# Low-half computation of the turned attention output split anew between Vector and GpSimd, with the start-up loads merged and reordered

A Trainium2 kernel in raw Bass, reviewed for correctness before it was run.

## The reference

~~~python
import math
import jax, jax.numpy as jnp
from jax import lax
import numpy as np
D_MODEL = 2048
BATCH = 1
SEQ = 256
DEPTH = 2
N_MIXERS = 2
A_HEAD_DIM = 128
A_HEADS = D_MODEL // (2 * A_HEAD_DIM)
A_V_DIM = 2 * A_HEAD_DIM
A_QK = A_HEADS * 2 * A_HEAD_DIM
A_WIDTH = A_HEADS * A_V_DIM
A_IN = 2 * A_QK + 2 * A_WIDTH
B_GROUPS = ((128, 1), (512, 4), (2048, 16))
B_HEAD_DIM = 128
B_HEADS = D_MODEL // B_HEAD_DIM
B_WIDTH = B_HEADS * B_HEAD_DIM
B_IN = 3 * len(B_GROUPS) * B_WIDTH + B_WIDTH
Q_BLOCK = 128
RMS_EPS = 1e-6
kernel_name = "hybrid_diffattn_dilated_gated"
def rms_norm(x, g):
    xf = x.astype(jnp.float32)
    y = xf * lax.rsqrt(jnp.mean(xf * xf, axis=-1, keepdims=True) + RMS_EPS)
    return (y * g.astype(jnp.float32)).astype(x.dtype)
def alibi_slopes(n):
    return jnp.exp2(-8.0 * (jnp.arange(n, dtype=jnp.float32) + 1.0) / n)
def lambda_init_fn(layer_idx):
    return 0.8 - 0.6 * math.exp(-0.3 * layer_idx)
def diff_attention(q1, q2, k1, k2, v, lam):
    b, s, h, d = q1.shape
    nblk = s // Q_BLOCK
    slopes = alibi_slopes(h)
    kpos = jnp.arange(s)
    scale = d ** -0.5
    def one_block(args):
        qa, qb, i = args
        qpos = i * Q_BLOCK + jnp.arange(Q_BLOCK)
        dist = qpos[:, None] - kpos[None, :]
        bias = -slopes[:, None, None] * dist.astype(jnp.float32)
        causal = dist >= 0
        s1 = jnp.einsum('bqhd,bshd->bhqs', qa, k1).astype(jnp.float32) * scale + bias
        s2 = jnp.einsum('bqhd,bshd->bhqs', qb, k2).astype(jnp.float32) * scale + bias
        p1 = jax.nn.softmax(jnp.where(causal, s1, -jnp.inf), axis=-1)
        p2 = jax.nn.softmax(jnp.where(causal, s2, -jnp.inf), axis=-1)
        p = (p1 - lam * p2).astype(v.dtype)
        return jnp.einsum('bhqs,bshe->bqhe', p, v)
    def to_blocks(t):
        return t.reshape(b, nblk, Q_BLOCK, h, d).transpose(1, 0, 2, 3, 4)
    out = lax.map(one_block, (to_blocks(q1), to_blocks(q2), jnp.arange(nblk)))
    return out.transpose(1, 0, 2, 3, 4).reshape(b, s, h, 2 * d)
def dilated_group(q, k, v, window, dilation, slopes):
    b, s, h, dh = q.shape
    w = window // dilation
    L = s // dilation
    nblk = -(-L // w)
    Lp = nblk * w
    scale = dh ** -0.5
    def split(t):
        t = t.reshape(b, L, dilation, h, dh).transpose(0, 2, 1, 3, 4)
        return jnp.pad(t, ((0, 0), (0, 0), (0, Lp - L), (0, 0), (0, 0)))
    def band(t):
        tb = t.reshape(b, dilation, nblk, w, h, dh)
        prev = jnp.pad(tb, ((0, 0), (0, 0), (1, 0), (0, 0), (0, 0), (0, 0)))[:, :, :-1]
        return jnp.concatenate([prev, tb], axis=3)
    qb = split(q).reshape(b, dilation, nblk, w, h, dh)
    kb = band(split(k))
    vb = band(split(v))
    rel = (jnp.arange(w)[:, None] + w) - jnp.arange(2 * w)[None, :]
    key_sub = jnp.arange(nblk)[:, None] * w - w + jnp.arange(2 * w)[None, :]
    valid = ((rel >= 0) & (rel <= w))[None] & (key_sub >= 0)[:, None, :]
    bias = -slopes[:, None, None] * (rel * dilation).astype(jnp.float32)
    sc = jnp.einsum('brnqhd,brnkhd->brnhqk', qb, kb).astype(jnp.float32) * scale + bias
    sc = jnp.where(valid[:, None], sc, -jnp.inf)
    m = jnp.max(sc, axis=-1, keepdims=True)
    p = jnp.exp(sc - m)
    den = jnp.sum(p, axis=-1, keepdims=True)
    out = jnp.einsum('brnhqk,brnkhd->brnqhd', (p / den).astype(v.dtype), vb)
    lse = (m + jnp.log(den))[..., 0]
    out = out.reshape(b, dilation, Lp, h, dh)[:, :, :L].transpose(0, 2, 1, 3, 4).reshape(b, s, h, dh)
    lse = lse.transpose(0, 1, 2, 4, 3).reshape(b, dilation, Lp, h)[:, :, :L]
    lse = lse.transpose(0, 2, 1, 3).reshape(b, s, h)
    return out, lse
def mixer_a(hn, w_in, lam_q1, lam_k1, lam_q2, lam_k2, subln, w_out, lam_init):
    b, s, _ = hn.shape
    proj = hn @ w_in
    q, k, v, z = jnp.split(proj, [A_QK, 2 * A_QK, 2 * A_QK + A_WIDTH], axis=-1)
    q = q.reshape(b, s, A_HEADS, 2, A_HEAD_DIM)
    k = k.reshape(b, s, A_HEADS, 2, A_HEAD_DIM)
    v = v.reshape(b, s, A_HEADS, A_V_DIM)
    f32 = jnp.float32
    lam = (jnp.exp(jnp.sum(lam_q1.astype(f32) * lam_k1.astype(f32)))
           - jnp.exp(jnp.sum(lam_q2.astype(f32) * lam_k2.astype(f32))) + lam_init)
    o = diff_attention(q[:, :, :, 0], q[:, :, :, 1], k[:, :, :, 0], k[:, :, :, 1], v, lam)
    o = rms_norm(o, subln) * (1.0 - lam_init)
    o = o.reshape(b, s, A_WIDTH) * jax.nn.silu(z)
    return o @ w_out
def mixer_b(hn, w_in, w_out):
    b, s, _ = hn.shape
    n_g = len(B_GROUPS)
    proj = hn @ w_in
    qkv = proj[..., :3 * n_g * B_WIDTH].reshape(b, s, n_g, 3, B_HEADS, B_HEAD_DIM)
    z = proj[..., 3 * n_g * B_WIDTH:]
    slopes = alibi_slopes(B_HEADS)
    outs, lses = [], []
    for g, (window, dil) in enumerate(B_GROUPS):
        o, l = dilated_group(qkv[:, :, g, 0], qkv[:, :, g, 1], qkv[:, :, g, 2], window, dil, slopes)
        outs.append(o)
        lses.append(l)
    alpha = jax.nn.softmax(jnp.stack(lses, axis=0), axis=0)
    o = jnp.sum(alpha[..., None].astype(hn.dtype) * jnp.stack(outs, axis=0), axis=0)
    o = o.reshape(b, s, B_WIDTH) * jax.nn.silu(z)
    return o @ w_out
def setup_inputs(seed: int = 0) -> dict:
    key = jax.random.key(seed)
    ks = jax.random.split(key, 13)
    n_a = (DEPTH + 1) // 2
    n_b = DEPTH // 2
    nrm = jax.random.normal
    f32 = jnp.float32
    return {
        "x": nrm(ks[0], (BATCH, SEQ, D_MODEL), f32),
        "norm_a": 1.0 + 0.1 * nrm(ks[1], (n_a, D_MODEL), f32),
        "w_in_a": nrm(ks[2], (n_a, D_MODEL, A_IN), f32) * D_MODEL ** -0.5,
        "lam_q1": 0.1 * nrm(ks[3], (n_a, A_HEAD_DIM), f32),
        "lam_k1": 0.1 * nrm(ks[4], (n_a, A_HEAD_DIM), f32),
        "lam_q2": 0.1 * nrm(ks[5], (n_a, A_HEAD_DIM), f32),
        "lam_k2": 0.1 * nrm(ks[6], (n_a, A_HEAD_DIM), f32),
        "subln_a": 1.0 + 0.1 * nrm(ks[7], (n_a, A_V_DIM), f32),
        "w_out_a": nrm(ks[8], (n_a, A_WIDTH, D_MODEL), f32) * A_WIDTH ** -0.5,
        "norm_b": 1.0 + 0.1 * nrm(ks[9], (n_b, D_MODEL), f32),
        "w_in_b": nrm(ks[10], (n_b, D_MODEL, B_IN), f32) * D_MODEL ** -0.5,
        "w_out_b": nrm(ks[11], (n_b, B_WIDTH, D_MODEL), f32) * B_WIDTH ** -0.5,
        "norm_f": 1.0 + 0.1 * nrm(ks[12], (D_MODEL,), f32),
    }
def reference(x, norm_a, w_in_a, lam_q1, lam_k1, lam_q2, lam_k2, subln_a, w_out_a,
              norm_b, w_in_b, w_out_b, norm_f):
    h = x
    for i in range(DEPTH):
        j = i // N_MIXERS
        if i % N_MIXERS == 0:
            y = mixer_a(rms_norm(h, norm_a[j]), w_in_a[j], lam_q1[j], lam_k1[j], lam_q2[j],
                        lam_k2[j], subln_a[j], w_out_a[j], lambda_init_fn(i))
        else:
            y = mixer_b(rms_norm(h, norm_b[j]), w_in_b[j], w_out_b[j])
        h = h + y
    return rms_norm(h, norm_f)
_drawn_inputs = setup_inputs
def setup_inputs(seed=0):
    import zlib
    import numpy as np
    out = dict(_drawn_inputs(seed))
    spreads = {}
    factors = {'lam_q1': 2.953}
    for name, (base, spread) in spreads.items():
        noise = np.random.default_rng([zlib.crc32(name.encode()), seed]).standard_normal(out[name].shape)
        drawn = base * np.exp(spread * noise) if base else spread * noise
        out[name] = __import__('jax').numpy.asarray(drawn.astype(out[name].dtype))
    for name, factor in factors.items():
        out[name] = (out[name] * factor).astype(out[name].dtype)
    return out
~~~

## The kernel before

This version passed the check below.

Parts that the change does not touch are left out, as marked.

~~~python
from contextlib import ExitStack
import math
import numpy as np
import concourse.bass as bass
from concourse import mybir
from concourse.alu_op_type import AluOpType as ALU
F32 = mybir.dt.float32
F32R = mybir.dt.float32r
ACT = mybir.ActivationFunctionType
AX = mybir.AxisListType
P = 128
D_MODEL = 2048
SEQ = 256
TOK = SEQ // P
KT = D_MODEL // P
COLS = 512
PIECE_KT = 2
PIECES = KT // PIECE_KT
RING = 4
OUT_CHUNKS = D_MODEL // COLS
HEAD = 128
SCALE = HEAD ** -0.5
RMS_EPS = 1e-6
A_HEADS = 8
A_VDIM = 256
A_ITER = 4
A_CHUNKS = 4
B_HEADS = 16
B_GROUPS = ((128, 1), (512, 4), (2048, 16))
NG = len(B_GROUPS)
B_ITER = 4
B_CHUNKS = 3 * NG + 1
B_HPI = B_HEADS // B_ITER
SPAN = P + SEQ
B_WIDTHS = tuple(SEQ if dilation % TOK else P for _, dilation in B_GROUPS)
B_STARTS = tuple(sum(B_WIDTHS[:g]) for g in range(NG))
B_SPAN = sum(B_WIDTHS)
DIST_STARTS = [SPAN + TOK * a for a in B_STARTS]
LAM_INIT = 0.8 - 0.6 * math.exp(0.0)
MASKED = -1.0e30
HALVES = (slice(0, COLS // 2), slice(COLS // 2, COLS))
LAST_PARTS = ((0, slice(0, COLS)), (1, HALVES[0]), (1, HALVES[1]))
SQ_COLS = OUT_CHUNKS + 1
SQ_NORM = TOK * SQ_COLS
ROUNDS_A = A_CHUNKS * PIECES // RING
ROUNDS_B = B_CHUNKS * PIECES // RING
ROUNDS_OUT = OUT_CHUNKS * PIECES // RING
OUT_A = A_ITER * ROUNDS_A
LAYER_B = OUT_A + ROUNDS_OUT
OUT_B = LAYER_B + B_ITER * ROUNDS_B
ALL_PIECES = (OUT_B + ROUNDS_OUT) * RING
POOL_SLOT = RING - 1
A_TR, B_TR = 6, 4 * NG + TOK * B_HPI
A_NAT, B_NAT = 3, 3 * NG
A_QK, B_QK = 4, NG * B_HPI
A_PV, B_PV = 2, B_HPI
A_STEPS, B_STEPS = 10, 9
X_BANKS = 6
PIECE_BEFORE_X = {4: 0, 5: 1, 6: 2}
P_TURNS = {(7, 5): 0, (7, 6): 1, (7, 7): 2, (8, 1): 3}
FIRST_TURNS = 2
FIRST_TURNS_SLOT = 6
LATER_TURNS = PIECES - FIRST_TURNS
O_TURNS = {0: (2,), 1: (3,), 2: (4,), 3: (5,), 4: (6,), 6: (7,)}
STORES = ((1, 0), (0, 0), (1, 1), (1, 2), (0, 1), (1, 3), (0, 2), (0, 3))
DVE_STORES = ((1, 0), (1, 1), (1, 2), (1, 3), (0, 3))
class Links:
    def __init__(self, eng, sem):
        self.eng, self.sem, self.n, self.base = eng, sem, 0, 0
    def link(self, ins):
        self.n += 1
        ins.then_inc(self.sem, 1)
        self.eng.wait_ge(self.sem, self.base + self.n)
def hybrid(nc, x, w_in_a, w_out_a, w_in_b, w_out_b, norm_a, norm_b, norm_f, subln, lams, dist,
           slopes, ident, out):
    with ExitStack() as ctx:
        def sem(name):
            return ctx.enter_context(nc.semaphore(name))
        start = (nc.sbuf_base + 31) // 32 * 32
        total = [0]
        places = []
        def place(name, shape, dt, at=None):
            size = 4 * int(np.prod(shape[1:]))
            offset = total[0] if at is None else at
            if at is None:
                total[0] += (size + 31) // 32 * 32
# ... lines 87 to 91 left out
        first = total[0]
        place("xa_hi", [P, KT, SEQ], F32R)
        place("xa_lo", [P, KT, SEQ], F32R)
        place("oa_hi", [P, KT, SEQ], F32R, first)
        place("oa_lo", [P, KT, SEQ], F32R, first + 4 * KT * SEQ)
        after = place("ob_nat", [P, TOK, D_MODEL], F32, first)
        place("v_b", [P, NG, TOK, COLS], F32, after)
        second = total[0]
        place("xb_hi", [P, KT, SEQ], F32R)
        place("xb_lo", [P, KT, SEQ], F32R)
        place("ob_hi", [P, KT, SEQ], F32R, second)
        place("ob_lo", [P, KT, SEQ], F32R, second + 4 * KT * SEQ)
        after = place("oa_nat", [P, TOK, D_MODEL], F32, second)
        after = place("v_a", [P, 1, TOK, COLS], F32, after)
# ... lines 106 to 112 left out
        place("t_b", [P, B_HPI, TOK, B_SPAN], F32)
        place("pt_b", [P, B_HPI, TOK, B_SPAN], F32)
        place("pt_a", [P, 2, SPAN], F32, third)
        after = place("normf_sb", [P, D_MODEL], F32, third)
        place("final", [P, TOK, D_MODEL], F32, after)
        place("og", [P, TOK, COLS], F32)
        place("e", [P, TOK, COLS], F32)
        place("squares", [P, TOK, COLS], F32)
        place("dist_sb", [P, SPAN + TOK * B_SPAN], F32)
        place("ident_sb", [P, P], F32)
        place("slopes_sb", [P, A_HEADS + B_HEADS], F32)
        place("norm_a_sb", [P, KT], F32)
        place("norm_b_sb", [P, KT], F32)
        place("subln_sb", [P, A_VDIM], F32)
        place("lams_sb", [P, 4, HEAD], F32)
        place("lam_prod", [P, 2, HEAD], F32)
        place("lam", [P, 8], F32)
        place("nm", [P, 2, 4], F32)
        place("den", [P, 2, 4], F32)
        place("rden", [P, 2, 4], F32)
        place("ssq", [P, TOK, SQ_COLS], F32)
# ... lines 134 to 136 left out
        place("rstd_nat", [P, TOK], F32)
        place("nrstd", [P, 2, TOK], F32)
        place("rstd2", [P, 2, TOK], F32)
        place("consts", [P, 5, 8], F32)
        ctx.enter_context(nc.sbuf_tensor("arena", [P, total[0] // 4 + 8], F32))
        sb = {name: nc.alloc_sbuf_tensor_at(name, shape, dt, offset=start + offset)
              for name, shape, dt, offset in places}
        raw, w_hi, w_lo, h, nat = (sb[n] for n in ("raw", "w_hi", "w_lo", "h", "nat"))
        q_t, k_t, og, e = (sb[n] for n in ("q_t", "k_t", "og", "e"))
        squares, dist_sb, ident_sb, slopes_sb = (
            sb[n] for n in ("squares", "dist_sb", "ident_sb", "slopes_sb"))
        lam, nm, den, rden, ssq, ssq2, ms, rstd, rstd_nat, nrstd, rstd2, consts = (
            sb[n] for n in ("lam", "nm", "den", "rden", "ssq", "ssq2", "ms", "rstd",
                            "rstd_nat", "nrstd",
                            "rstd2", "consts"))
        t_a, p_a, pt_a, t_b, pt_b = (sb[n] for n in ("t_a", "p_a", "pt_a", "t_b", "pt_b"))
        proj = ctx.enter_context(nc.psum_tensor("proj", [P, 2, TOK, COLS], F32))
        turned = ctx.enter_context(nc.psum_tensor("turned", [P, 2, COLS], F32))
        score = ctx.enter_context(nc.psum_tensor("score", [P, 2, COLS], F32))
        landed = [sem(f"landed{s}") for s in range(RING)]
        x_landed = [sem(f"x_landed{c}") for c in range(OUT_CHUNKS)]
        first_landed = sem("first_landed")
        const_landed = sem("const_landed")
        normf_landed = sem("normf_landed")
        hi_done = sem("hi_done")
        lo_done = [sem(f"lo_done{s}") for s in range(RING)]
        pe_used = sem("pe_used")
        xt_turned = sem("xt_turned")
        xt_hi = sem("xt_hi")
        xt_lo = sem("xt_lo")
        ot_turned = sem("ot_turned")
        ot_hi = sem("ot_hi")
        first_lo = sem("first_lo")
        ot_lo = sem("ot_lo")
        tr_turned = sem("tr_turned")
        tr_copied = sem("tr_copied")
        nat_ready = sem("nat_ready")
        qk_done = sem("qk_done")
        t_ready = sem("t_ready")
        max_ready = sem("max_ready")
        exp_done = sem("exp_done")
        p_ready = sem("p_ready")
        pv_done = sem("pv_done")
# ... lines 180 to 208 left out
        V_B, Z_B = 2 * NG, B_CHUNKS - 1
# ... lines 210 to 226 left out
        def lo_part(eng, r0, n):
            s = n % RING
            eng.wait_ge(hi_done, r0 * RING + (n + 1))
            eng.tensor_tensor(w_lo[:, s], raw[:, s], w_hi[:, s], ALU.subtract
                              ).then_inc(lo_done[s], 1)
        block = ctx.enter_context(nc.Block())
        @block.sync
        def _(sp):
            def piece(view, col, r0, c, j):
                s, n = j % RING, c * PIECES + j
                if not isinstance(r0, int) or r0 + n // RING > 0:
                    sp.wait_ge(lo_done[s], r0 + n // RING)
                sp.dma_start(raw[:, s].rearrange("p (t n) -> p t n", t=PIECE_KT),
                             view[:, PIECE_KT * j:PIECE_KT * (j + 1), col]
                             ).then_inc(landed[s], 16)
            def columns(start):
                return bass.ds(start, COLS)
            for c in range(OUT_CHUNKS):
                if c >= 2:
                    piece(w_a, slice(0, COLS), 0, 0, c - 2)
                sp.dma_start(h[:, :, COLS * c:COLS * (c + 1)],
                             x_v[:, :, COLS * c:COLS * (c + 1)]).then_inc(x_landed[c], 16)
            for j in range(2, RING):
                piece(w_a, slice(0, COLS), 0, 0, j)
            for to, of in ((sb["norm_b_sb"][:, :], norm_b), (slopes_sb[:, :], slopes),
                           (sb["subln_sb"][:, :], subln),
                           (sb["lams_sb"][:, :, :].rearrange("p a b -> p (a b)"), lams),
                           (dist_sb[:, :], dist)):
                sp.dma_start(to, of).then_inc(const_landed, 16)
            for c in range(A_CHUNKS):
                for j in range(PIECES):
                    if c * PIECES + j >= RING:
                        piece(w_a, slice(c * D_MODEL, c * D_MODEL + COLS), 0, c, j)
            with sp.Fori(1, A_ITER) as i:
                for c in range(A_CHUNKS):
                    for j in range(PIECES):
                        piece(w_a, columns(i * COLS + c * D_MODEL), i * ROUNDS_A, c, j)
            for c in range(OUT_CHUNKS):
                for j in range(PIECES):
                    piece(wo_a, slice(c * COLS, c * COLS + COLS), OUT_A, c, j)
            with sp.Fori(0, B_ITER) as i:
                for c in range(B_CHUNKS):
                    for j in range(PIECES):
                        piece(w_b, columns(i * COLS + b_first[c]), i * ROUNDS_B + LAYER_B, c, j)
            sp.wait_ge(tr_copied, A_ITER * A_TR + B_ITER * B_TR)
            sp.dma_start(sb["normf_sb"][:, :], norm_f).then_inc(normf_landed, 16)
            for c in range(OUT_CHUNKS):
                for j in range(PIECES):
                    piece(wo_b, slice(c * COLS, c * COLS + COLS), OUT_B, c, j)
            for b, c in STORES:
# ... lines 277 to 281 left out
                sp.dma_start(out_v[:, b, cut], sb["final"][:, b, cut]).then_inc(stored, 16)
            sp.wait_ge(stored, len(STORES) * 16)
        @block.tensor
        def _(pe):
# ... lines 286 to 327 left out
            def scores_b(n, g, bank):
                for b in range(TOK):
                    own_keys = slice(P * b, P * (b + 1))
                    width = B_WIDTHS[g]
                    last = product(score[:, bank, width * b:width * (b + 1)], q_t[:, n, own_keys],
                                   k_t[:, n, slice(0, SEQ) if width == SEQ else own_keys])
                last.then_inc(qk_done, 1)
            def turn_p(of, bank):
                for n in range(of.shape[1] // P):
                    last = turn(turned[:, bank], P * n, of[:, P * n:P * (n + 1)])
                last.then_inc(tr_turned, 1)
            pe.wait_ge(first_landed, 32)
            for n in range(2 * OUT_CHUNKS):
                pe.wait_ge(x_landed[n // 2], 16)
                if n >= X_BANKS:
                    pe.wait_ge(xt_lo, n - X_BANKS + 1)
                turn_x(n, 0)
            def turn_o(n, o_nat, layer):
                pe.wait_ge(o_ready, layer * TOK * A_ITER + n + 1)
                if n in (2, 3):
                    pe.wait_ge(first_lo, layer * FIRST_TURNS + n - 1)
                elif n > 3:
                    pe.wait_ge(ot_hi, layer * PIECES + n - 1)
                for k in range(2):
                    for b in range(TOK):
                        last = turn(turned[:, n % 2], SEQ * k + P * b,
                                    o_nat[:, b, P * (2 * n + k):P * (2 * n + k + 1)])
                last.then_inc(ot_turned, 1)
            def iteration_a(i, last_one):
                for c in range(A_CHUNKS):
                    for j in range(PIECES):
                        if c in (1, 2) and j in (1, 2):
# ... lines 360 to 374 left out
                        if c == 3 and j == 6:
                            pe.wait_ge(tr_copied, i * A_TR + A_TR)
                            pe.wait_ge(nat_ready, i * A_NAT + A_NAT)
                            for n in range(2):
# ... lines 379 to 383 left out
                                pe.matmul(score[:, n, A_VDIM:], pt_a[:, n, 2 * P:], v[:, 1],
                                          start=False, stop=True).then_inc(pv_done, 1)
                        if last_one and (c, j) == (A_CHUNKS - 1, FIRST_TURNS_SLOT):
                            for n in range(FIRST_TURNS):
                                turn_o(n, sb["oa_nat"], 0)
                        if c == 0:
                            pe.wait_ge(xt_lo, j + 1)
                        split_ready(i * ROUNDS_A, c, j)
                        matmuls(sb["xa_hi"], sb["xa_lo"], c, j)
            with pe.Fori(0, A_ITER - 1) as i:
                iteration_a(i, False)
            iteration_a(A_ITER - 1, True)
            def out_projection(o_nat, o_hi, o_lo, first_round, layer, turn_h):
                for c in range(OUT_CHUNKS):
                    for j in range(PIECES):
                        if c == 0:
                            for n in O_TURNS.get(j, ()):
                                turn_o(n, o_nat, layer)
                            if j < FIRST_TURNS:
                                pe.wait_ge(first_lo, layer * FIRST_TURNS + j + 1)
                            else:
                                pe.wait_ge(ot_lo, layer * LATER_TURNS + j - FIRST_TURNS + 1)
                        if c >= 1 and turn_h and j in (1, 2):
                            n = 2 * (c - 1) + j - 1
                            pe.wait_ge(h_ready, c)
                            if n >= 2:
                                pe.wait_ge(xt_lo, PIECES + n - 1)
                            turn_x(n, PIECES)
                        split_ready(first_round, c, j)
                        if (c, j) == (OUT_CHUNKS - 1, PIECES - 1):
                            last_matmuls(o_hi, o_lo)
                        else:
                            matmuls(o_hi, o_lo, c, j)
            out_projection(sb["oa_nat"], sb["oa_hi"], sb["oa_lo"], OUT_A, 0, True)
            for b in range(TOK):
                for n in (6, 7):
                    pe.wait_ge(last_h, 1 if b == 0 else n - 4)
                    if b == 0:
                        pe.wait_ge(xt_lo, PIECES + n - 1)
                    turn_x(n, PIECES, (b,), b == TOK - 1)
            tr0, nat0, qk0 = A_ITER * A_TR, A_ITER * A_NAT, A_ITER * A_QK
            pv0 = A_ITER * A_PV
            def iteration_b(i, last_one):
                for c in range(B_CHUNKS):
                    for j in range(PIECES):
                        if 1 <= c <= V_B and j in (1, 2):
# ... lines 430 to 477 left out
        def _(act):
# ... lines 479 to 489 left out
            def copy_turned(to, bank, n, width):
                act.wait_ge(tr_turned, n)
                act.activation(to, turned[:, bank, 0:width], ACT.Copy).then_inc(tr_copied, 1)
            def x_hi(x_hi_sb, gain, n, base):
                act.wait_ge(xt_turned, base + n + 1)
                for k in range(2):
# ... lines 496 to 498 left out
            def sum_squares(c, last_count=None, tiles=(0, 1)):
                if c:
                    act.wait_ge(ssq_done, sq_base[0] + len(tiles) * c)
                for b in tiles:
                    for n, cut in enumerate(HALVES if c == OUT_CHUNKS - 1 else (slice(0, COLS),)):
                        if last_count is not None and n <= b:
                            act.wait_ge(last_h, last_count + b + n + 1)
                        act.activation(squares[:, b, cut],
                                       h[:, b, COLS * c + cut.start:COLS * c + cut.stop],
                                       ACT.Square, accum_out=ssq[:, b, c + n:c + n + 1]
                                       ).then_inc(ssq_done, 1)
                if c == OUT_CHUNKS - 1:
                    sq_base[0] += len(tiles) * SQ_COLS
            sq_base = [0]
            def z_part(c, layer):
                for b in range(TOK):
                    act.activation(e[:, b], proj[:, c % 2, b, :], ACT.Exp,
                                   scale=nrstd[:, layer, b:b + 1]).then_inc(z_exp, 1)
            act.dma_start(ident_sb[:, :], ident).then_inc(first_landed, 16)
            act.dma_start(sb["norm_a_sb"][:, :], norm_a).then_inc(first_landed, 16)
            act.wait_ge(dve_link, 4)
            act.activation(consts[:, 4, :], consts[:, 2, :], ACT.Exp)
            act.wait_ge(first_landed, 32)
            for n in range(2 * OUT_CHUNKS):
                if n in PIECE_BEFORE_X:
                    split(0, PIECE_BEFORE_X[n])
                x_hi(sb["xa_hi"], sb["norm_a_sb"], n, 0)
            split(0, POOL_SLOT)
            for c in range(OUT_CHUNKS):
                sum_squares(c, tiles=(0,))
            act.wait_ge(lam_dot, 2)
            act.activation(lam[:, 2:4], lam[:, 0:2], ACT.Exp).then_inc(lam_exp, 1)
            def o_hi_part(n, o_hi, layer):
                act.wait_ge(ot_turned, layer * PIECES + n + 1)
                copy, (hi, of) = nat[:, n % 2, :], o_parts(o_hi, n, layer)
                if n >= FIRST_TURNS:
                    if n >= FIRST_TURNS + 2:
                        act.wait_ge(ot_lo, layer * LATER_TURNS + n - FIRST_TURNS - 1)
                    if layer:
                        copy = copy.rearrange("p (k q b) -> p k b q", k=2, b=TOK)
                    act.activation(copy, of if layer else turned[:, n % 2, :], ACT.Copy)
                act.activation(hi, of, ACT.Copy).then_inc(ot_hi, 1)
            def iteration_a(i, last_one):
                for c in range(A_CHUNKS):
                    for j in range(PIECES):
                        if c in (1, 2) and j in (1, 2):
                            to = (q_t, k_t)[c - 1]
                            copy_turned(to[:, 2 * (j - 1):2 * j, :], j - 1,
                                        i * A_TR + (2 * (c - 1) + j), 2 * SEQ)
                        if c == 3 and j == 0:
                            act.wait_ge(max_ready, i + 1)
                            for n in range(4):
                                for b, cut in ((0, slice(0, P)), (1, slice(P, SPAN))):
                                    last = act.activation(
                                        t_a[:, n, cut], t_a[:, n, cut], ACT.Exp, scale=SCALE,
# ... lines 554 to 583 left out
            iteration_a(A_ITER - 1, True)
            def out_projection(o_hi, first_round, layer):
                for c in range(OUT_CHUNKS):
                    for j in range(PIECES):
# ... lines 588 to 601 left out
            tr0 = A_ITER * A_TR
            def iteration_b(i, last_one):
                for c in range(B_CHUNKS):
                    for j in range(PIECES):
# ... lines 606 to 644 left out
            for c in range(OUT_CHUNKS - 1):
                cut = slice(COLS * c, COLS * (c + 1))
                act.activation(sb["final"][:, 0, cut], sb["final"][:, 0, cut], ACT.Copy,
                               scale=rstd[:, 2, 0:1]).then_inc(final_act, 1)
        @block.vector
        def _(dve):
            own = Links(dve, dve_link)
            link = own.link
            def split(r0, n):
                if n % RING != POOL_SLOT:
                    lo_part(dve, r0, n)
            def x_lo(hi, lo, gain, n, base):
                dve.wait_ge(xt_hi, base + n + 1)
                for k in range(2):
                    to, of = x_parts(lo, n, k, base)
                    last = dve.scalar_tensor_tensor(to, of, gain[:, 2 * n + k:2 * n + k + 1],
                                                    x_parts(hi, n, k, base)[0], ALU.mult,
                                                    ALU.subtract)
                last.then_inc(xt_lo, 1)
            def o_lo_part(n, o_hi, o_lo, layer):
                dve.wait_ge(ot_hi, layer * PIECES + n + 1)
                lo, of = o_parts(o_lo, n, layer)
                dve.tensor_tensor(lo, of, o_parts(o_hi, n, layer)[0], ALU.subtract
                                  ).then_inc(first_lo, 1)
            def mean_square(count):
                dve.wait_ge(ssq_done, count)
                dve.tensor_reduce(ms[:, 0, 0:TOK], ssq[:, :, :], AX.X, ALU.add
                                  ).then_inc(ms_done, 1)
            def biased(to, n, slope, start, count):
                dve.wait_ge(qk_done, count)
                shape = to.shape
                minus_dist = dist_sb[:, start:start + shape[1] * shape[2]]
                of = score[:, n % 2, 0:shape[1] * shape[2]]
                minus_dist, of = (v.rearrange("p (b n) -> p b n", b=shape[1])
# ... lines 679 to 692 left out
                link(last)
                dve.tensor_tensor(o_nat[:, :, bass.ds(i * COLS + cut.start, COLS // 2)],
                                  e[:, :, cut], og[:, :, cut], ALU.mult).then_inc(o_ready, 1)
            for n, value in enumerate((1.0 / D_MODEL, 1.0 / A_VDIM, RMS_EPS, -0.5)):
                dve.memset(consts[:, n, :], value).then_inc(dve_link, 1)
                own.n += 1
            for n in range(2 * OUT_CHUNKS):
                if n in PIECE_BEFORE_X:
                    split(0, PIECE_BEFORE_X[n])
                x_lo(sb["xa_hi"], sb["xa_lo"], sb["norm_a_sb"], n, 0)
            for c, cuts in enumerate(((slice(0, COLS),),) * (OUT_CHUNKS - 1) + (HALVES,)):
                for n, cut in enumerate(cuts):
                    part = h[:, 1, COLS * c + cut.start:COLS * c + cut.stop]
                    link(dve.tensor_tensor_reduce(squares[:, 1, cut], part, part, 1.0, 0.0,
                                                  ALU.mult, ALU.add, ssq[:, 1, c + n:c + n + 1]))
            dve.wait_ge(const_landed, 5 * 16)
            lams_sb = sb["lams_sb"]
            for n in range(2):
                dve.tensor_tensor_reduce(sb["lam_prod"][:, n], lams_sb[:, 2 * n],
# ... lines 712 to 715 left out
            for j in range(PIECES):
                if j == 1:
                    dve.wait_ge(lam_exp, 1)
                    link(dve.tensor_tensor(lam[:, 4:5], lam[:, 3:4], lam[:, 2:3], ALU.subtract))
                    link(dve.tensor_scalar(lam[:, 5:6], lam[:, 4:5], -LAM_INIT, None, ALU.add))
                    mean_square(SQ_COLS)
# ... lines 722 to 726 left out
            def iteration_a(i, last_one):
                own.base, own.n = i * A_STEPS + before, 0
                for c in range(1, A_CHUNKS + 1):
                    for j in range(PIECES):
# ... lines 731 to 742 left out
                        if c == 3 and j == 2:
                            dve.wait_ge(exp_done, i + 1)
                            link(dve.reciprocal(rden[:, :, :], den[:, :, :]))
                            for b, cut in ((0, slice(0, P)), (1, slice(P, SPAN))):
                                for hd in range(2):
                                    last = dve.tensor_scalar(
# ... lines 749 to 751 left out
                            link(last)
                            for b, cut in ((0, slice(0, P)), (1, slice(P, SPAN))):
                                for hd in range(2):
                                    last = dve.scalar_tensor_tensor(
# ... lines 756 to 759 left out
                        if c == 3 and j == 6:
                            for hd in range(2):
                                dve.wait_ge(pv_done, i * A_PV + (hd + 1))
                                dve.tensor_copy(
                                    og[:, :, A_VDIM * hd:A_VDIM * (hd + 1)],
                                    score[:, hd, :].rearrange("p (b n) -> p b n", b=TOK)
                                ).then_inc(pv_out, 1)
                        if last_one and (c, j) == (A_CHUNKS - 1, FIRST_TURNS_SLOT):
                            for n in range(FIRST_TURNS):
                                o_lo_part(n, sb["oa_hi"], sb["oa_lo"], 0)
                        if c == A_CHUNKS and j == 0:
                            dve.wait_ge(rstd2_done, i + 1)
                            for hd in range(2):
                                for b in range(TOK):
                                    part = og[:, b, A_VDIM * hd:A_VDIM * (hd + 1)]
                                    last = dve.scalar_tensor_tensor(
                                        part, part, rstd2[:, hd, b:b + 1], sb["subln_sb"][:, :],
                                        ALU.mult, ALU.mult)
                            link(last)
                        step = j if last_one else j - 1
                        if c == A_CHUNKS and step in (0, 2):
                            sigmoid(step // 2, i * TOK + TOK)
                        if c == A_CHUNKS and step in (1, 3):
                            gate(step // 2, A_CHUNKS - 1, 0, sb["oa_nat"], i)
                        split(i * ROUNDS_A, c * PIECES + j + RING)
                assert own.n == A_STEPS, own.n
# ... lines 786 to 789 left out
            def out_projection(first_round, layer):
                for c in range(OUT_CHUNKS):
                    cut = slice(COLS * c, COLS * (c + 1))
                    for j in range(PIECES):
                        if c >= 1 and layer == 0 and j in (1, 2):
# ... lines 795 to 812 left out
            def pre_last(b):
                dve.wait_ge(last_h, len(LAST_PARTS) + (1, len(LAST_PARTS))[b])
                cut = slice(D_MODEL - COLS, D_MODEL)
                dve.tensor_tensor(sb["final"][:, b, cut], h[:, b, cut], sb["normf_sb"][:, cut],
# ... lines 817 to 829 left out
            def iteration_b(i, last_one):
                own.base, own.n = i * B_STEPS + before, 0
                for c in range(1, B_CHUNKS + 1):
                    for j in range(PIECES):
# ... lines 834 to 839 left out
                        if (c, j) in ((6, 7), (7, 0)):
                            two = slice(2 * (c - 6), 2 * (c - 6) + 2)
                            dve.wait_ge(t_ready, i * B_QK + (qk0 + B_QK))
                            link(dve.tensor_reduce(rden[:, :, two].rearrange("p b h -> p h b"),
# ... lines 844 to 850 left out
                        if c == Z_B and 1 <= j <= B_HPI:
                            hd = j - 1
                            dve.wait_ge(pv_done, i * B_PV + (pv0 + hd + 1))
                            for b in range(TOK):
                                last = dve.tensor_scalar(
                                    og[:, b, HEAD * hd:HEAD * (hd + 1)],
                                    score[:, hd % 2, P * b:P * (b + 1)], rden[:, b, hd:hd + 1],
                                    None, ALU.mult)
                            last.then_inc(pv_out, 1)
                        if last_one and (c, j) == (Z_B, FIRST_TURNS_SLOT):
                            for n in range(FIRST_TURNS):
                                o_lo_part(n, sb["ob_hi"], sb["ob_lo"], 1)
                        if c == B_CHUNKS and j in (0, 2):
                            sigmoid(j // 2, i * TOK + (A_ITER * TOK + TOK))
                        if c == B_CHUNKS and j in (1, 3):
                            if j == 1:
                                dve.wait_ge(pv_out, i * B_PV + (pv0 + B_PV))
                            gate(j // 2, Z_B, 1, sb["ob_nat"], i)
                        split(i * ROUNDS_B + LAYER_B, c * PIECES + j + RING)
                assert own.n == B_STEPS, own.n
            with dve.Fori(0, B_ITER - 1) as i:
                iteration_b(i, False)
# ... lines 873 to 879 left out
            for b, c in DVE_STORES:
                if c == OUT_CHUNKS - 1:
                    dve.wait_ge(last_pre, TOK)
                cut = slice(COLS * c, COLS * (c + 1))
                dve.tensor_scalar(sb["final"][:, b, cut], sb["final"][:, b, cut],
                                  rstd[:, 2, b:b + 1], None, ALU.mult).then_inc(final_dve, 1)
        @block.gpsimd
        def _(pool):
# ... lines 888 to 893 left out
            def token_norm(n):
                pool.wait_ge(ms_done, n + 1)
                rsqrt(rstd_nat[:, :] if n == 1 else rstd[:, n, :], ms[:, 0, 0:TOK], ms[:, 1, 0:TOK], 0, rstd_done)
            def split(r0, n):
                if n % RING == POOL_SLOT and r0 * RING + n < ALL_PIECES:
                    lo_part(pool, r0, n)
            def o_lo_part(o_hi, o_lo, n, layer):
                pool.wait_ge(ot_hi, layer * PIECES + n + 1)
                pool.tensor_tensor(o_lo[:, 2 * n:2 * n + 2, :],
                                   nat[:, n % 2, :].rearrange("p (k s) -> p k s", k=2),
                                   o_hi[:, 2 * n:2 * n + 2, :], ALU.subtract).then_inc(ot_lo, 1)
            def out_projection(o_hi, o_lo, first_round, layer):
                for c in range(OUT_CHUNKS):
                    for j in range(PIECES):
                        if c == 0:
                            for n in O_TURNS.get(j, ()):
                                o_lo_part(o_hi, o_lo, n, layer)
                        if c >= 1 and j == 1 and layer == 1:
                            pool.wait_ge(h_ready, OUT_CHUNKS - 1 + c)
                            cut = slice(COLS * (c - 1), COLS * c)
                            for b in range(TOK):
                                last = pool.tensor_tensor(sb["final"][:, b, cut], h[:, b, cut],
                                                          sb["normf_sb"][:, cut], ALU.mult)
                            last.then_inc(pre_done, 1)
                        split(first_round, c * PIECES + j + RING)
            pool.wait_ge(dve_link, 4)
# ... lines 920 to 931 left out
            own.base, own.n = 0, before + 2 * A_ITER
            out_projection(sb["oa_hi"], sb["oa_lo"], OUT_A, 0)
            token_norm(1)
            pool.wait_ge(rstd_done, 2)
# ... lines 936 to 946 left out
def distances():
# ... lines 948 to 951 left out
    place = np.arange(P)
    parts = [part(place, place, 1, SEQ), part(P + place, np.arange(SEQ), 1, SEQ)]
    tokens = [TOK * place + b for b in range(TOK)]
    for (window, dilation), width in zip(B_GROUPS, B_WIDTHS):
        for b in range(TOK):
            keys = np.concatenate(tokens) if width == SEQ else tokens[b]
            parts.append(part(tokens[b], keys, dilation, window))
    return np.concatenate(parts, 1).astype(np.float32)
def slope_table():
    slopes = [2.0 ** (-8.0 * (np.arange(n) + 1.0) / n) / SCALE for n in (A_HEADS, B_HEADS)]
    return np.tile(np.concatenate(slopes).astype(np.float32)[None, :], (P, 1))
def kernel(x, norm_a, w_in_a, lam_q1, lam_k1, lam_q2, lam_k2, subln_a, w_out_a, norm_b, w_in_b,
           w_out_b, norm_f):
    import concourse.bacc as bacc
    from concourse.bass_utils import run_bass_kernel_spmd
    def rows(v, n):
        return np.ascontiguousarray(np.broadcast_to(np.asarray(v).reshape(1, n), (P, n)))
    def by_tile(v):
        return np.ascontiguousarray(np.asarray(v).reshape(KT, P).T)
    arrays = {
        "x_dram": np.asarray(x)[0],
        "w_in_a_dram": np.asarray(w_in_a)[0],
        "w_out_a_dram": np.asarray(w_out_a)[0],
        "w_in_b_dram": np.asarray(w_in_b)[0],
        "w_out_b_dram": np.asarray(w_out_b)[0],
        "norm_a_dram": by_tile(norm_a),
        "norm_b_dram": by_tile(norm_b),
        "norm_f_dram": rows(norm_f, D_MODEL),
        "subln_dram": rows(subln_a, A_VDIM),
        "lams_dram": np.concatenate([rows(v, HEAD) for v in (lam_q1, lam_k1, lam_q2, lam_k2)], 1),
        "dist_dram": distances(),
        "slopes_dram": slope_table(),
        "ident_dram": np.eye(P, dtype=np.float32),
    }
    arrays = {k: np.ascontiguousarray(v) for k, v in arrays.items()}
    nc = bacc.Bacc("TRN2", target_bir_lowering=False, num_devices=1)
    ins = [nc.dram_tensor(k, v.shape, mybir.dt.from_np(v.dtype), kind="ExternalInput").ap()
           for k, v in arrays.items()]
    out = nc.dram_tensor("out_dram", (SEQ, D_MODEL), F32, kind="ExternalOutput").ap()
    hybrid(nc, *ins, out)
    got = run_bass_kernel_spmd(nc, [arrays], core_ids=[0])
    return got.results[0]["out_dram"].reshape(1, SEQ, D_MODEL)
~~~

## The change

The last of the eight turned output pieces, like the first two, now gets its low half on the Vector engine straight from PSUM, so ScalarE skips one copy to `nat` and GpSimd skips one subtraction at the end of the first output chunk. The tuples `DIRECT_LO` and `COPIED_LO`, with one semaphore each, state which pieces take which route. At the start, the identity and the first norm's gains arrive in one DMA into `first_sb`. Weight pieces 1 to 3 are queued after all four chunks of x, so that the first transposes are fed sooner.

~~~diff
--- before.py
+++ after.py
@@ -59,9 +59,10 @@
 PIECE_BEFORE_X = {4: 0, 5: 1, 6: 2}
 P_TURNS = {(7, 5): 0, (7, 6): 1, (7, 7): 2, (8, 1): 3}
 FIRST_TURNS = 2
 FIRST_TURNS_SLOT = 6
-LATER_TURNS = PIECES - FIRST_TURNS
+DIRECT_LO = (0, 1, 7)
+COPIED_LO = (2, 3, 4, 5, 6)
 O_TURNS = {0: (2,), 1: (3,), 2: (4,), 3: (5,), 4: (6,), 6: (7,)}
 STORES = ((1, 0), (0, 0), (1, 1), (1, 2), (0, 1), (1, 3), (0, 2), (0, 3))
 DVE_STORES = ((1, 0), (1, 1), (1, 2), (1, 3), (0, 3))
 class Links:
@@ -70,10 +71,10 @@
     def link(self, ins):
         self.n += 1
         ins.then_inc(self.sem, 1)
         self.eng.wait_ge(self.sem, self.base + self.n)
-def hybrid(nc, x, w_in_a, w_out_a, w_in_b, w_out_b, norm_a, norm_b, norm_f, subln, lams, dist,
-           slopes, ident, out):
+def hybrid(nc, x, w_in_a, w_out_a, w_in_b, w_out_b, first_in, norm_b, norm_f, subln, lams,
+           dist, slopes, out):
     with ExitStack() as ctx:
         def sem(name):
             return ctx.enter_context(nc.semaphore(name))
         start = (nc.sbuf_base + 31) // 32 * 32
@@ -118,11 +119,10 @@
         place("og", [P, TOK, COLS], F32)
         place("e", [P, TOK, COLS], F32)
         place("squares", [P, TOK, COLS], F32)
         place("dist_sb", [P, SPAN + TOK * B_SPAN], F32)
-        place("ident_sb", [P, P], F32)
+        place("first_sb", [P, P + KT], F32)
         place("slopes_sb", [P, A_HEADS + B_HEADS], F32)
-        place("norm_a_sb", [P, KT], F32)
         place("norm_b_sb", [P, KT], F32)
         place("subln_sb", [P, A_VDIM], F32)
         place("lams_sb", [P, 4, HEAD], F32)
         place("lam_prod", [P, 2, HEAD], F32)
@@ -142,10 +142,10 @@
         sb = {name: nc.alloc_sbuf_tensor_at(name, shape, dt, offset=start + offset)
               for name, shape, dt, offset in places}
         raw, w_hi, w_lo, h, nat = (sb[n] for n in ("raw", "w_hi", "w_lo", "h", "nat"))
         q_t, k_t, og, e = (sb[n] for n in ("q_t", "k_t", "og", "e"))
-        squares, dist_sb, ident_sb, slopes_sb = (
-            sb[n] for n in ("squares", "dist_sb", "ident_sb", "slopes_sb"))
+        squares, dist_sb, slopes_sb = (sb[n] for n in ("squares", "dist_sb", "slopes_sb"))
+        ident_sb, norm_a_sb = sb["first_sb"][:, 0:P], sb["first_sb"][:, P:]
         lam, nm, den, rden, ssq, ssq2, ms, rstd, rstd_nat, nrstd, rstd2, consts = (
             sb[n] for n in ("lam", "nm", "den", "rden", "ssq", "ssq2", "ms", "rstd",
                             "rstd_nat", "nrstd",
                             "rstd2", "consts"))
@@ -165,10 +165,10 @@
         xt_hi = sem("xt_hi")
         xt_lo = sem("xt_lo")
         ot_turned = sem("ot_turned")
         ot_hi = sem("ot_hi")
-        first_lo = sem("first_lo")
-        ot_lo = sem("ot_lo")
+        direct_lo = sem("direct_lo")
+        copied_lo = sem("copied_lo")
         tr_turned = sem("tr_turned")
         tr_copied = sem("tr_copied")
         nat_ready = sem("nat_ready")
         qk_done = sem("qk_done")
@@ -241,13 +241,13 @@
                              ).then_inc(landed[s], 16)
             def columns(start):
                 return bass.ds(start, COLS)
             for c in range(OUT_CHUNKS):
-                if c >= 2:
-                    piece(w_a, slice(0, COLS), 0, 0, c - 2)
+                if c == 2:
+                    piece(w_a, slice(0, COLS), 0, 0, 0)
                 sp.dma_start(h[:, :, COLS * c:COLS * (c + 1)],
                              x_v[:, :, COLS * c:COLS * (c + 1)]).then_inc(x_landed[c], 16)
-            for j in range(2, RING):
+            for j in range(1, RING):
                 piece(w_a, slice(0, COLS), 0, 0, j)
             for to, of in ((sb["norm_b_sb"][:, :], norm_b), (slopes_sb[:, :], slopes),
                            (sb["subln_sb"][:, :], subln),
                            (sb["lams_sb"][:, :, :].rearrange("p a b -> p (a b)"), lams),
@@ -335,20 +335,26 @@
             def turn_p(of, bank):
                 for n in range(of.shape[1] // P):
                     last = turn(turned[:, bank], P * n, of[:, P * n:P * (n + 1)])
                 last.then_inc(tr_turned, 1)
-            pe.wait_ge(first_landed, 32)
+            pe.wait_ge(first_landed, 16)
             for n in range(2 * OUT_CHUNKS):
                 pe.wait_ge(x_landed[n // 2], 16)
                 if n >= X_BANKS:
                     pe.wait_ge(xt_lo, n - X_BANKS + 1)
                 turn_x(n, 0)
+            def wait_lo(n, layer):
+                if n in DIRECT_LO:
+                    pe.wait_ge(direct_lo, layer * len(DIRECT_LO) + DIRECT_LO.index(n) + 1)
+                else:
+                    pe.wait_ge(copied_lo, layer * len(COPIED_LO) + COPIED_LO.index(n) + 1)
             def turn_o(n, o_nat, layer):
                 pe.wait_ge(o_ready, layer * TOK * A_ITER + n + 1)
-                if n in (2, 3):
-                    pe.wait_ge(first_lo, layer * FIRST_TURNS + n - 1)
-                elif n > 3:
-                    pe.wait_ge(ot_hi, layer * PIECES + n - 1)
+                if n >= 2:
+                    if n - 2 in DIRECT_LO:
+                        wait_lo(n - 2, layer)
+                    else:
+                        pe.wait_ge(ot_hi, layer * PIECES + n - 1)
                 for k in range(2):
                     for b in range(TOK):
                         last = turn(turned[:, n % 2], SEQ * k + P * b,
                                     o_nat[:, b, P * (2 * n + k):P * (2 * n + k + 1)])
@@ -398,12 +404,9 @@
                     for j in range(PIECES):
                         if c == 0:
                             for n in O_TURNS.get(j, ()):
                                 turn_o(n, o_nat, layer)
-                            if j < FIRST_TURNS:
-                                pe.wait_ge(first_lo, layer * FIRST_TURNS + j + 1)
-                            else:
-                                pe.wait_ge(ot_lo, layer * LATER_TURNS + j - FIRST_TURNS + 1)
+                            wait_lo(j, layer)
                         if c >= 1 and turn_h and j in (1, 2):
                             n = 2 * (c - 1) + j - 1
                             pe.wait_ge(h_ready, c)
                             if n >= 2:
@@ -513,28 +516,27 @@
             def z_part(c, layer):
                 for b in range(TOK):
                     act.activation(e[:, b], proj[:, c % 2, b, :], ACT.Exp,
                                    scale=nrstd[:, layer, b:b + 1]).then_inc(z_exp, 1)
-            act.dma_start(ident_sb[:, :], ident).then_inc(first_landed, 16)
-            act.dma_start(sb["norm_a_sb"][:, :], norm_a).then_inc(first_landed, 16)
+            act.dma_start(sb["first_sb"][:, :], first_in).then_inc(first_landed, 16)
             act.wait_ge(dve_link, 4)
             act.activation(consts[:, 4, :], consts[:, 2, :], ACT.Exp)
-            act.wait_ge(first_landed, 32)
+            act.wait_ge(first_landed, 16)
             for n in range(2 * OUT_CHUNKS):
                 if n in PIECE_BEFORE_X:
                     split(0, PIECE_BEFORE_X[n])
-                x_hi(sb["xa_hi"], sb["norm_a_sb"], n, 0)
+                x_hi(sb["xa_hi"], norm_a_sb, n, 0)
             split(0, POOL_SLOT)
             for c in range(OUT_CHUNKS):
                 sum_squares(c, tiles=(0,))
             act.wait_ge(lam_dot, 2)
             act.activation(lam[:, 2:4], lam[:, 0:2], ACT.Exp).then_inc(lam_exp, 1)
             def o_hi_part(n, o_hi, layer):
                 act.wait_ge(ot_turned, layer * PIECES + n + 1)
                 copy, (hi, of) = nat[:, n % 2, :], o_parts(o_hi, n, layer)
-                if n >= FIRST_TURNS:
-                    if n >= FIRST_TURNS + 2:
-                        act.wait_ge(ot_lo, layer * LATER_TURNS + n - FIRST_TURNS - 1)
+                if n in COPIED_LO:
+                    if n - 2 in COPIED_LO:
+                        act.wait_ge(copied_lo, layer * len(COPIED_LO) + COPIED_LO.index(n - 2) + 1)
                     if layer:
                         copy = copy.rearrange("p (k q b) -> p k b q", k=2, b=TOK)
                     act.activation(copy, of if layer else turned[:, n % 2, :], ACT.Copy)
                 act.activation(hi, of, ACT.Copy).then_inc(ot_hi, 1)
@@ -664,9 +666,9 @@
             def o_lo_part(n, o_hi, o_lo, layer):
                 dve.wait_ge(ot_hi, layer * PIECES + n + 1)
                 lo, of = o_parts(o_lo, n, layer)
                 dve.tensor_tensor(lo, of, o_parts(o_hi, n, layer)[0], ALU.subtract
-                                  ).then_inc(first_lo, 1)
+                                  ).then_inc(direct_lo, 1)
             def mean_square(count):
                 dve.wait_ge(ssq_done, count)
                 dve.tensor_reduce(ms[:, 0, 0:TOK], ssq[:, :, :], AX.X, ALU.add
                                   ).then_inc(ms_done, 1)
@@ -698,9 +700,9 @@
                 own.n += 1
             for n in range(2 * OUT_CHUNKS):
                 if n in PIECE_BEFORE_X:
                     split(0, PIECE_BEFORE_X[n])
-                x_lo(sb["xa_hi"], sb["xa_lo"], sb["norm_a_sb"], n, 0)
+                x_lo(sb["xa_hi"], sb["xa_lo"], norm_a_sb, n, 0)
             for c, cuts in enumerate(((slice(0, COLS),),) * (OUT_CHUNKS - 1) + (HALVES,)):
                 for n, cut in enumerate(cuts):
                     part = h[:, 1, COLS * c + cut.start:COLS * c + cut.stop]
                     link(dve.tensor_tensor_reduce(squares[:, 1, cut], part, part, 1.0, 0.0,
@@ -766,8 +768,12 @@
                                 ).then_inc(pv_out, 1)
                         if last_one and (c, j) == (A_CHUNKS - 1, FIRST_TURNS_SLOT):
                             for n in range(FIRST_TURNS):
                                 o_lo_part(n, sb["oa_hi"], sb["oa_lo"], 0)
+                        if last_one and c == A_CHUNKS:
+                            for n in O_TURNS.get(j, ()):
+                                if n in DIRECT_LO:
+                                    o_lo_part(n, sb["oa_hi"], sb["oa_lo"], 0)
                         if c == A_CHUNKS and j == 0:
                             dve.wait_ge(rstd2_done, i + 1)
                             for hd in range(2):
                                 for b in range(TOK):
@@ -859,8 +865,12 @@
                             last.then_inc(pv_out, 1)
                         if last_one and (c, j) == (Z_B, FIRST_TURNS_SLOT):
                             for n in range(FIRST_TURNS):
                                 o_lo_part(n, sb["ob_hi"], sb["ob_lo"], 1)
+                        if last_one and c == B_CHUNKS:
+                            for n in O_TURNS.get(j, ()):
+                                if n in DIRECT_LO:
+                                    o_lo_part(n, sb["ob_hi"], sb["ob_lo"], 1)
                         if c == B_CHUNKS and j in (0, 2):
                             sigmoid(j // 2, i * TOK + (A_ITER * TOK + TOK))
                         if c == B_CHUNKS and j in (1, 3):
                             if j == 1:
@@ -900,15 +910,16 @@
             def o_lo_part(o_hi, o_lo, n, layer):
                 pool.wait_ge(ot_hi, layer * PIECES + n + 1)
                 pool.tensor_tensor(o_lo[:, 2 * n:2 * n + 2, :],
                                    nat[:, n % 2, :].rearrange("p (k s) -> p k s", k=2),
-                                   o_hi[:, 2 * n:2 * n + 2, :], ALU.subtract).then_inc(ot_lo, 1)
+                                   o_hi[:, 2 * n:2 * n + 2, :], ALU.subtract).then_inc(copied_lo, 1)
             def out_projection(o_hi, o_lo, first_round, layer):
                 for c in range(OUT_CHUNKS):
                     for j in range(PIECES):
                         if c == 0:
                             for n in O_TURNS.get(j, ()):
-                                o_lo_part(o_hi, o_lo, n, layer)
+                                if n in COPIED_LO:
+                                    o_lo_part(o_hi, o_lo, n, layer)
                         if c >= 1 and j == 1 and layer == 1:
                             pool.wait_ge(h_ready, OUT_CHUNKS - 1 + c)
                             cut = slice(COLS * (c - 1), COLS * c)
                             for b in range(TOK):
@@ -973,16 +984,15 @@
         "w_in_a_dram": np.asarray(w_in_a)[0],
         "w_out_a_dram": np.asarray(w_out_a)[0],
         "w_in_b_dram": np.asarray(w_in_b)[0],
         "w_out_b_dram": np.asarray(w_out_b)[0],
-        "norm_a_dram": by_tile(norm_a),
+        "first_dram": np.concatenate([np.eye(P, dtype=np.float32), by_tile(norm_a)], 1),
         "norm_b_dram": by_tile(norm_b),
         "norm_f_dram": rows(norm_f, D_MODEL),
         "subln_dram": rows(subln_a, A_VDIM),
         "lams_dram": np.concatenate([rows(v, HEAD) for v in (lam_q1, lam_k1, lam_q2, lam_k2)], 1),
         "dist_dram": distances(),
         "slopes_dram": slope_table(),
-        "ident_dram": np.eye(P, dtype=np.float32),
     }
     arrays = {k: np.ascontiguousarray(v) for k, v in arrays.items()}
     nc = bacc.Bacc("TRN2", target_bir_lowering=False, num_devices=1)
     ins = [nc.dram_tensor(k, v.shape, mybir.dt.from_np(v.dtype), kind="ExternalInput").ap()
~~~

## The check

The check is the build for the chip, then a run in the instruction-level simulator with its race detector on. The run must end, and the outputs must be finite and agree with the reference within bounds. The ways it can end:

A. it passes
B. a data race: two accesses to the same memory (SBUF, PSUM or DRAM) that nothing orders, a PSUM bank conflict among them
C. a semaphore race: a wait that different increments can meet, or an increment or clear that is not ordered with a wait and can change what the wait sees
D. deadlock or hang: instructions wait on each other for ever, whether the build finds the cycle, the simulator stops, or the run times out
E. NaN or inf turns up in an output or on the way
F. wrong values: finite, but they differ from the reference by more than the check allows
G. a read of memory that was never written or still holds another tile's data, or an access out of bounds
H. the build refuses the kernel: no space, an operand or instruction that the hardware rules do not allow, or a check of the builder such as low-precision accumulation
I. the chip stops the program with an error

## The review, before the run

**Semaphore counts.** `direct_lo` is raised only by the DVE. In the last A trip it does pieces 0 and 1 at `(A_CHUNKS - 1, FIRST_TURNS_SLOT)`. Piece 7 follows at `c == A_CHUNKS`, j = 6, because `O_TURNS[6]` is `(7,)`. Layer B repeats this, so there are three increments per layer in the order 0, 1, 7, which is the order of `DIRECT_LO`. PE's waits are 1, 2, 3 and then 4, 5, 6. `copied_lo` is raised only by Pool, for pieces 2 to 6, giving five per layer against waits 1–5 and 6–10. Each semaphore has one producer engine working in order. `ot_hi` still rises eight times per layer, because the increment sits outside the `COPIED_LO` branch.

**PSUM `turned`.** Piece 7 is in bank 1 and is now read by ACT and then DVE.
- The DVE read waits for `ot_hi >= layer * PIECES + 8`, so it cannot meet ACT's read in that bank. The Trainium skill's page "PSUM — Partial Sum Buffer" counts even two engines' reads of one bank and quadrant as a collision.
- PE reaches any later write of the bank only after `wait_lo(7, layer)` at c = 0, j = 7, which is DVE's completion.
- Before turns 2 and 3, PE waits for `direct_lo` 1 and 2, as before. Before turns 4 to 7, pieces 2 to 5 are copied ones, so `ot_hi >= n - 1` still covers the bank.

**`nat`.** ACT's waits before pieces 4, 5 and 6 are `copied_lo` 1, 2 and 3, the same values as the old formula. Piece 7 no longer writes `nat`. Pool's last reads are piece 5 (half 1) and piece 6 (half 0). PE waits for counts 4 and 5 at j = 5 and 6, so layer B's use of `nat` remains behind them through PE's later work.

**Deadlock.** This is the place deserving the least trust, because the DVE now blocks at j = 6 before it splits output piece 10.
- `ot_hi` 8 needs PE's `turn_o(7)`, which stands before PE's `wait_lo(6)` at j = 6.
- That turn needs `o_ready` 8, given by the DVE's gates at j = 1 and 3, and `ot_hi` 6.
- PE's matmuls up to j = 5 need weight pieces 0 to 5. The DVE finishes its share of those by j = 1, and Pool owns piece 3.
- ACT may need landed pieces up to about 11 by then. Their raw slots are freed by the low parts of pieces up to 7, all earlier than this wait.
- Piece 10 is first needed at (1, 2). `wait_lo(7)` comes at (0, 7), and the DVE posts it before going on. There is no cycle, and layer B has the same shape.

**Reuse of SBUF.** `oa_lo` tiles 14 and 15 lie over `xa_lo`. The DVE write follows `ot_hi` 8, hence `ot_turned`, hence all of layer A's matmuls. `ob_lo` over `xb_lo` is ordered alike.

**Start-up.** One DMA feeds `first_sb`, and both visible waits fell from 32 to 16. The DVE reads the gains only after `xt_hi`, which follows ACT's wait. Piece 1 moves behind x chunk 3 and pieces 2 and 3 stay behind it. Each slot keeps its own `landed` semaphore, and no load there waits for compute.

**Shapes and arguments.** 128 + 16 columns take 576 bytes, equal to the old 512 + 64. `np.concatenate` gives [128, 144] float32. The dictionary order matches `first_in, norm_b, …, slopes`. Slices of `first_sb` keep partition dim 0 with a row step of 144 elements. Slicing an already sliced view is ordinary here.

**Operands and numerics.** The new subtraction has one PSUM and one SBUF input, exactly as for pieces 0 and 1. `o_parts` already served n = 7 on ACT. The values equal those formerly taken through the `nat` copy.

**Remaining doubt.** Unshown lines could use a removed name such as `ot_lo` or `LATER_TURNS`. Nothing shown suggests it.

A 93%, B 2%, C 1%, D 1%, E 0.5%, F 1%, G 0.5%, H 1%, I 0%.
Forecast: A.

## The result

The version passed the check.

## Why

The version passed: it built, ran to its end with the race detector on, and agreed with the reference. The explanations below are read from the code, and every slip named is not run.

**Counts on `direct_lo`.** The DVE alone raises it.
- Pieces 0 and 1 come at `(A_CHUNKS - 1, FIRST_TURNS_SLOT)` in the last trip. `O_TURNS` holds neither, so the new loop cannot do them twice.
- Piece 7 comes from `O_TURNS[6]`. That makes three increments per layer, in the order of `DIRECT_LO = (0, 1, 7)`.
- `layer * len(DIRECT_LO) + DIRECT_LO.index(n) + 1` gives waits 1, 2, 3 and then 4, 5, 6.
- Had the old factor `FIRST_TURNS` stayed, layer B's wait for piece 0 would be 3. Layer A's piece 7 already meets that, so PE could overwrite bank 0 or use `ob_lo` before the DVE was done.

**Counts on `copied_lo`.** Pool alone raises it, five times per layer, because of `if n in COPIED_LO`. ACT's waits before pieces 4, 5 and 6 are 1, 2 and 3 in layer A, the same as before. Without that test in Pool, Pool would also handle piece 7. It would subtract from a `nat` half that holds piece 5, and layer B's counts would run one ahead.

**The PSUM bank of piece 7.** Two engines now read `turned[:, 1]` for it.
- ACT's read ends with `.then_inc(ot_hi, 1)`. The DVE starts behind `dve.wait_ge(ot_hi, layer * PIECES + n + 1)`, which is 8 in layer A, so the reads are in sequence.
- PE's next turns come after `wait_lo(j, layer)` at j = 7, which is the DVE's completion. A wait there on `ot_hi` alone would have covered ACT's read but not the DVE's.
- `ot_hi` still rises eight times per layer, because its increment stands outside the `COPIED_LO` branch.

**Progress.** In DVE order, the gates stand at j = 1 and 3 of the pass `c == A_CHUNKS`, and the wait for piece 7 stands at j = 6.
- In PE order, `turn_o(7)` stands at j = 6 of chunk 0, and `wait_lo(7)` stands at j = 7.
- The DVE waits for `ot_hi` 8, which needs `turn_o(7)`, which needs `o_ready` 8. The DVE has posted that at j = 3.
- PE reaches `wait_lo(7)` afterwards, and the DVE answers without needing more from PE.
- The split the DVE holds back is piece 10 (4 * 8 + 6 + 4 = 42, less the 32 pieces of the A trip), first used by PE at chunk 1, j = 2.
- Had the low part of piece 7 been put at j = 0, the DVE would have waited for a turn that needs its own later gate.

**Start-up.** One DMA gives 16 on `first_landed`, and PE and ACT both wait for 16. A wait left at 32 would never be met. The DVE reads the gains only behind `xt_hi`. `first_sb` takes 576 bytes, the 512 + 64 of the two old buffers, and the argument order follows the dictionary.

**Not settled.** The definitions of `x_parts`, `o_parts` and `turn_x` and most of ACT's `out_projection` are left out, so their part rests on the pass alone. No timing is shown, so whether either change saves time is open.

## On a chip

The simulator pass does not show the result or the speed on a chip. The new sharing of a PSUM bank by ACT and DVE is ordered by semaphores attached to the engine instructions themselves, which is what the Trainium skill's page "PSUM — Partial Sum Buffer" asks for. Nothing shown measures the gain from the reordered loads or the dropped copy.

## The review in hindsight

The forecast was right. The deciding step was to pair each new count with one producer in order ("three increments per layer in the order 0, 1, 7") and then to trace the DVE's new wait at j = 6 back to gates it had already done.

One step was loose. The review says the low parts of pieces up to 7 are "all earlier than this wait". Piece 7 of the weights belongs to Pool (7 % 4 is `POOL_SLOT`), and program order on the DVE says nothing about Pool. What closes it is Pool's own order: at j = 3 it does output piece 5, which needs `ot_hi` 6, and then splits weight piece 7. Neither step needs the low part that the DVE is waiting to compute. The conclusion stands.

The doubt about removed names in left-out lines was fair, and the pass answers it for the lines that were executed.

## What to carry to other kernels

When work items move from one engine to another, recount each semaphore per layer: who raises it, in what order, and with what per-layer factor in every wait. If the new engine reads a PSUM bank that another engine also reads, check that the two reads are in sequence and that the next writer waits for the later one. Then place the new blocking wait in its engine's program order and check that every step of that engine which it depends on, directly or through other engines, stands before it there; trace the other engines' steps in their own order.
